# A change to a kernel

A Trainium2 kernel in raw Bass. Each change is traced through the code before it is run; then its result is given, and at the end why.

## The inputs

From the reference program:

~~~python
D_MODEL = 1024
BATCH = 1
SEQ = 256
DEPTH = 2
GRID_W = 64
CTX_LEN = 256
N_MIXERS = 2
N_A_LAYERS = (DEPTH + 1) // 2
N_B_LAYERS = DEPTH // 2
D_FF = 2816
N_MOD = 9
EPS = 1e-6
ROPE_BASE = 10000.0
Q_BLOCK = 128
NEG_INF = -1e30
A_HEADS = 8
A_HEAD_DIM = 64
A_V_DIM = 2 * A_HEAD_DIM
A_QKV_COLS = 3 * A_HEADS * A_V_DIM
A_WIDTH = A_HEADS * A_V_DIM
B_Q_HEADS = 16
B_KV_HEADS = 4
B_HEAD_DIM = 64
B_GROUP = B_Q_HEADS // B_KV_HEADS
B_QKV_COLS = (B_Q_HEADS + 2 * B_KV_HEADS) * B_HEAD_DIM
B_WIDTH = B_Q_HEADS * B_HEAD_DIM
WINDOW = 128
BAND_BLOCK = 128
HEAD_DIM = 64
NORM_EPS = 1e-6
RWKV_HEADS = 8
RWKV_WIDTH = RWKV_HEADS * HEAD_DIM
RWKV_DECAY_RANK = 64
RWKV_ICLR_RANK = 64
RWKV_GATE_RANK = 128
RWKV_GN_EPS = 64e-5
NSA_Q_HEADS = 8
NSA_KV_GROUPS = 2
NSA_CMP_LEN = 32
NSA_CMP_STRIDE = 16
NSA_CMP_HIDDEN = 256
NSA_SEL_BLOCK = 64
NSA_SEL_TOPN = 16
NSA_WINDOW = 512
NSA_FORCE_SCORE = 1e9
SWA_Q_HEADS = 8
SWA_KV_HEADS = 2
SWA_WINDOW = 128
REL_BUCKETS = 32
PEER_HEADS = 8
def setup_inputs(seed=0):
    out = dict(first_inputs(seed))
    for name, value in second_inputs(seed + 1).items():
        if name != "x":
            out[name + "_2"] = value
    return out
def setup_inputs(seed=0):
    import zlib
    import numpy as np
    out = dict(_drawn_inputs(seed))
    spreads = {}
    factors = {'b_q_gain': 6.371,
     'b_k_gain': 6.087,
     'b_sink': 8.0,
     'ln2_w_2': 3.203,
     'lnf_w_2': 2.844,
     'rwkv_k_k_2': 4.841,
     'rwkv_ln_w_2': 4.67,
     'rwkv_ln_b_2': 4.17,
     'nsa_pe_k_2': 7.796,
     'swa_sinks_2': 7.122}
    for name, (base, spread) in spreads.items():
        noise = np.random.default_rng([zlib.crc32(name.encode()), seed]).standard_normal(out[name].shape)
        drawn = base * np.exp(spread * noise) if base else spread * noise
        out[name] = __import__('jax').numpy.asarray(drawn.astype(out[name].dtype))
    for name, factor in factors.items():
        out[name] = (out[name] * factor).astype(out[name].dtype)
    return out
~~~

## The kernel

This version passes the check below. Parts that the changes do not touch are left out, as marked.

~~~python
import math
from contextlib import ExitStack
import numpy as np
import concourse.bass as bass
from concourse import mybir
P = 128
F32 = mybir.dt.float32
F32R = mybir.dt.float32r
U32 = mybir.dt.uint32
I32 = mybir.dt.int32
ALU = mybir.AluOpType
ACT = mybir.ActivationFunctionType
AX = mybir.AxisListType.X
D = 1024
DC = D // P
LAT, CTX = 256, 256
TOK = LAT + CTX
FF = 2816
FC = FF // P
NMOD = 9
# ... lines 21 to 30 left out
CH = 64
GN_EPS = 64e-5
DECAY = -math.exp(-0.5)
N_CMP, CMP_LEN, CMP_STRIDE = 15, 32, 16
PEER_H, PEER_K, NKEYS = 8, 16, 128
# ... lines 36 to 38 left out
W_TILE = 16
W_SLOTS = 3
GROUP = W_TILE // 2
SPLITS = 4
HALF = FC // 2
HALF_GROUPS = HALF * (2 * DC + DC) // GROUP
GATED_GROUPS = 2 * HALF * DC // GROUP
ABREAST = 4
assert GROUP == DC
IN = dict(rw=0, nq=1792, nkc=2304, nvc=2432, nks=2560, nvs=2688, nkw=2816, nvw=2944, ngate=3072,
# ... lines 49 to 54 stand in the diff
        if len(plan) % W_TILE + width > W_TILE:
            while len(plan) % W_TILE:
                plan.append(None)
        plan.append((name, layer, row, col, width))
        plan.extend(["+"] * (width - 1))
    def align():
        while len(plan) % W_TILE:
            plan.append(None)
    def ffn(which, layer):
# ... lines 64 to 73 stand in the diff
                        add(f"ffn_{which}_wi", layer, k * P, half * FF + j * P)
            for m in range(DC):
                for f in range(part, part + HALF):
                    add(f"ffn_{which}_wo", layer, f * P, m * P)
    def square(name, layer, cols, rows=D, abreast=1):
# ... lines 79 to 87 left out
    for half in range(2):
# ... lines 89 to 134 left out
    while len(plan) % W_TILE:
        plan.append(None)
# ... lines 137 to 146 stand in the diff
W_TILES = len(PLAN) // W_TILE
def columns(widths):
    at, out = 0, {}
# ... lines 150 to 153 left out
VEC_AT, N_VEC = columns([
    ("ada_b", 2 * NMOD * DC), ("a_q_gain", 1), ("a_k_gain", 1), ("a_subln", 1), ("b_q_gain", 1),
    ("b_k_gain", 1), ("ln1", 2 * DC), ("ln2", 2 * DC), ("lnf", DC), ("mu", 2 * 14), ("w0", 2 * RC), ("a0", 2 * RC),
    ("k_k", 2 * RC), ("k_a", 2 * RC), ("r_k", 2 * RC), ("ln_w", 2 * RC), ("ln_b", 2 * RC), ("pe_k", 2 * 16),
# ... lines 158 to 166 stand in the diff
    n = np.maximum(dist, 0)
    nf = np.maximum(n, 16).astype(np.float32)
    large = 16 + (np.log(nf / 16) / math.log(128 / 16) * 16).astype(np.int32)
    return np.where(n < 16, n, np.minimum(large, 31))
def constants():
    c = np.zeros((P, N_CONST), np.float32)
    def put(name, a):
        at, w = CONST_AT[name]
        c[:, at:at + w] = np.asarray(a, np.float32).reshape(P, w)
# ... lines 176 to 181 stand in the diff
    for m in range(P):
        if m % 32 < 16:
            rot[m + 16, m] = -1
# ... lines 185 to 207 left out
    put("iota", np.tile(np.arange(PEER_K), (P, 1)))
    fold = np.zeros((4, 2, N_CMP + 1, 2, N_CMP), np.float32)
# ... lines 210 to 212 left out
    put("carry", np.tile(np.arange(LAT) % CH != 0, (P, 1)))
    put("eps", np.full((P, 1), EPS))
    put("gn_eps", np.full((P, 1), GN_EPS))
    oh = np.zeros((33, 2, OH), np.float32)
    dist = 255 - np.arange(OH)
    for n, last in enumerate((256, 128)):
        oh[t5_bucket(dist), n, np.arange(OH)] = 1
        oh[32, n] = np.where((dist >= 0) & (dist < last), 0, NEG)
# ... lines 221 to 223 left out
    def __init__(self, sem, unit=1):
        self.sem, self.unit, self.seen = sem, unit, {}
    def due(self, eng, n=1):
        self.seen[id(eng)] = self.seen.get(id(eng), 0) + n
        return self.unit * self.seen[id(eng)]
class Ring:
    def __init__(self, full, free, bufs):
        self.full, self.free, self.bufs = full, free, bufs
        self.claimed, self.taken = 0, 0
    def given_back(self, n=1):
        return max(self.claimed + n - len(self.bufs), 0)
    def filled(self, n=1):
        return self.taken + n
    def coming(self):
        return self.bufs[self.claimed % len(self.bufs)]
    def claim(self):
        self.claimed += 1
        return self.bufs[(self.claimed - 1) % len(self.bufs)]
# ... lines 242 to 248 stand in the diff
            return ctx.enter_context(nc.semaphore(name))
        def sb(name, shape, dt=F32):
            return ctx.enter_context(nc.sbuf_tensor(name, shape, dt))
        def signal(name, unit=1):
            return Signal(sem(name), unit)
        def ring(name, bufs):
            return Ring(sem(name + "_full"), sem(name + "_free"), bufs)
        xT = sb("xT", [P, DC, TOK])
        hT = sb("hT", [P, DC, TOK])
        wt = sb("wt", [P, W_SLOTS, W_TILE * P])
        ada_t = sb("ada_t", [P, 2, D])
        cst = sb("cst", [P, N_CONST])
        vec = sb("vec", [P, N_VEC])
        mod = sb("mod", [P, 2, NMOD * DC, 2])
        silu_cc = sb("silu_cc", [P, 2, D])
        rstd = sb("rstd", [P, TOK])
        small = sb("small", [P, 64])
        mini = sb("mini", [P, 784])
        with ExitStack() as split:
            def part(name, *shape):
                return split.enter_context(nc.sbuf_tensor(name, [P, *shape], F32R))
# ... lines 270 to 280 left out
        ps = ctx.enter_context(nc.psum_tensor("ps", [P, 8, 512], F32))
        def const(name, i=0, w=None):
            at, width = CONST_AT[name]
            w = w or width
            return cst[:, at + i * w:at + (i + 1) * w]
        def v(name, i=0, w=1):
            at = VEC_AT[name][0] + i
# ... lines 288 to 294 stand in the diff
            def __call__(self, *shape):
                n = int(np.prod(shape))
                a = arena[:, self.at:self.at + n]
                self.at += n
# ... lines 299 to 302 left out
                return a.rearrange(f"p ({' '.join(names)}) -> p {' '.join(names)}",
# ... lines 304 to 310 stand in the diff
        cond_loaded = sem("cond_loaded")
        silu_done = sem("silu_done")
        mod_set = sem("mod_set")
        sq_ready = signal("sq_ready")
# ... lines 315 to 318 left out
        sum_ready = signal("sum_ready")
# ... lines 320 to 322 left out
        D_ = ring("psd", [ps[:, i, :] for i in range(4)])
        A_ = ring("psa", [ps[:, 4 + i, :] for i in range(4)])
# ... lines 325 to 340 left out
        class Weights:
            def __init__(self, pe):
                self.pe, self.at, self.owed, self.tile = pe, 0, 0, None
            def next(self, *key, width=1):
                while PLAN[self.at] in (None, "+"):
                    self.at += 1
                assert PLAN[self.at] == (*key, width), (PLAN[self.at], key, width)
                tile, b = divmod(self.at, W_TILE)
                if self.tile != tile:
                    self.pe.wait_ge(w_full[tile % W_SLOTS], 16 * (tile // W_SLOTS + 1))
                    if self.tile is not None:
                        self.owed += 1
                    self.tile = tile
                self.at += 1
                return wt[:, tile % W_SLOTS, b * P:(b + width) * P]
# ... lines 356 to 358 left out
            def wait_for(self, *key):
                tile = PLAN.index((*key, 1)) // W_TILE
                self.pe.wait_ge(w_full[tile % W_SLOTS], 16 * (tile // W_SLOTS + 1))
# ... lines 362 to 372 left out
        def make_mm(pe, W):
            def mm(o, lhsT, rhs, start=True, stop=True, inc=None, **kw):
                ins = pe.matmul(o, lhsT, rhs, start=start, stop=stop, **kw)
                if inc is not None:
                    ins.then_inc(inc, 1)
                elif W.owed and not start:
                    ins.then_inc(w_free, 1)
                    W.owed -= 1
                return ins
            return mm
        def pe_project(pe, W, mm, name, l, cols, T, ring_of, src, parts_ready=False):
# ... lines 384 to 392 left out
        def pe_norm(pe, mm, T):
            pe.wait_ge(A_.free, A_.given_back())
            bank = A_.claim()
            for k in range(DC):
                pe.wait_ge(sq_ready.sem, sq_ready.due(pe))
                mm(bank[:, 0:T], ones, hT[:, k, 0:T], k == 0, k == DC - 1, A_.full if k == DC - 1 else None)
        def act_part(act, k, T, sq=hT):
            act.wait_ge(res_ready.sem, res_ready.due(act))
            act.activation(sq[:, k, 0:T], xT[:, k, 0:T], ACT.Square).then_inc(part_ready.sem, 1)
        def dve_part(dve, step, k, T, sq=hT, total=None):
# ... lines 403 to 407 left out
            if k == DC - 2:
                part_ready.due(dve)
                dve.sem_inc(sum_ready.sem, 1)
# ... lines 411 to 415 left out
        def pe_parts(pe, mm, T, idle=0):
            pe.wait_ge(A_.free, A_.given_back())
            bank = A_.claim()
            pe.wait_ge(sum_ready.sem, sum_ready.due(pe))
# ... lines 420 to 435 left out
            step(act.activation(out_, out_, ACT.Exp, scale=-0.5))
# ... lines 437 to 443 stand in the diff
            for k in range(DC):
                dve.scalar_tensor_tensor(out=hT[:, k, 0:T], in0=xT[:, k, 0:T], scalar=v(gain, first + k),
                                         in1=rstd[:, 0:T], op0=ALU.mult, op1=ALU.mult).then_inc(h_ready.sem, 1)
        def modulate(act, l, which, T, k):
# ... lines 448 to 452 left out
        def dve_residual(dve, step, m, l, which, T, last, nxt=None):
# ... lines 454 to 469 left out
            else:
# ... lines 471 to 479 stand in the diff
        split_ring = ring("split", [(w_hi[:, i], w_lo[:, i]) for i in range(SPLITS)])
        w_hi_ready = signal("w_hi_ready")
        h_hi_ready = signal("h_hi_ready")
        raw_ready = signal("raw_ready")
        def groups_of(name, layer, cols, col=0):
            first = PLAN.index((name, layer, 0, col, 1))
            assert first % W_TILE == 0
            return range(first // GROUP, first // GROUP + cols // P * DC // GROUP)
        def raw_group(g):
            return wt[:, (g // 2) % W_SLOTS, (g % 2) * GROUP * P:(g % 2 + 1) * GROUP * P]
        class SplitHi:
            def __init__(self, act, groups, begun=0, ahead=SPLITS):
                self.act, self.left = act, list(groups)[begun:]
                for _ in range(ahead - begun):
                    self.ahead()
            def ahead(self):
                if self.left:
                    g = self.left.pop(0)
                    self.act.wait_ge(w_full[(g // 2) % W_SLOTS], 16 * (g // 2 // W_SLOTS + 1))
                    self.act.wait_ge(split_ring.free, split_ring.given_back())
                    hi, _ = split_ring.claim()
                    self.act.activation(hi, raw_group(g), ACT.Copy).then_inc(w_hi_ready.sem, 1)
        split_done = [0]
        class SplitLo:
            def __init__(self, dve, step, groups, begun=0, ahead=SPLITS, kept=None):
                self.dve, self.step, self.left, self.kept = dve, step, list(groups)[begun:], kept
                for _ in range(ahead - begun):
                    self.ahead()
            def ahead(self):
                if self.left:
                    g = self.left.pop(0)
                    self.dve.wait_ge(w_hi_ready.sem, w_hi_ready.due(self.dve))
                    hi, lo = split_ring.bufs[split_done[0] % SPLITS]
# ... lines 513 to 519 stand in the diff
            return [*groups, *(following[:BEGUN] if following else ())]
        class SplitWeights:
            def __init__(self, pe, W):
                self.pe, self.W, self.group, self.owed = pe, W, None, 0
            def next(self, *key, width=1):
                W = self.W
                while PLAN[W.at] in (None, "+"):
                    W.at += 1
                assert PLAN[W.at] == (*key, width), (PLAN[W.at], key)
                group, b = divmod(W.at, GROUP)
                if self.group != group:
                    self.pe.wait_ge(split_ring.full, split_ring.filled())
                    self.bufs = split_ring.take()
                    if self.group is not None:
                        self.owed += 1
                    self.group = group
                W.at += 1
                return [w[:, b * P:(b + width) * P] for w in self.bufs]
            def mm(self, o, pairs, start, stop, inc):
                for i, (a, b) in enumerate(pairs):
                    ins = self.pe.matmul(o, a, b, start=start and i == 0, stop=stop and i == len(pairs) - 1)
                if inc is not None:
                    ins.then_inc(inc, 1)
                elif self.owed and not start:
                    ins.then_inc(split_ring.free, 1)
                    self.owed -= 1
# ... lines 546 to 548 left out
        def keep_on(pe, bank, n):
            for _ in range(n):
                pe.matmul(bank, ones, cst[:, 0:512], start=True, stop=True)
        def three(a, b):
# ... lines 553 to 559 stand in the diff
                return hi
            for k in range(DC - 1):
# ... lines 562 to 570 stand in the diff
            for i in range(0, len(columns), 2):
                ws = [high(k, c, bank) for c, _, bank in columns[i:i + 2]]
                if i == 0:
                    pe.wait_ge(h_ready.sem, h_ready.due(pe))
                for hi, (_, r, bank) in zip(ws, columns[i:i + 2]):
                    SW.mm(bank[:, 0:T], ((hi, h_lo[:, k, 0:T]),), False, True, r.full)
        def pe_split_project(pe, SW, name, cols, T, r, abreast=0, before=lambda k: None):
            if abreast:
                pe.wait_ge(r.free, r.given_back(abreast))
                pe_by_chunk(pe, SW, [(c, r, r.claim()) for c in cols[:abreast]], T, lambda k, c: (name, 0, k * P, c),
                            before)
            for c in cols[abreast:]:
                pe.wait_ge(r.free, r.given_back())
                bank = r.claim()
                for k in range(DC):
                    SW.mm(bank[:, 0:T], three(SW.next(name, 0, k * P, c), h_parts(k, 0, T)), k == 0, k == DC - 1,
                          r.full if k == DC - 1 else None)
        def pool_ada(pool, blocks):
# ... lines 589 to 624 stand in the diff
                    if m // DC in (1, 4, 7):
                        step(dve.tensor_scalar(a, a, 1.0, None, ALU.add))
                    elif m // DC in (2, 8):
                        step(dve.tensor_scalar(a, a, 0.5, None, ALU.mult))
        def dve_low(dve, k, T):
            dve.wait_ge(h_hi_ready.sem, h_hi_ready.due(dve))
            dve.tensor_tensor(h_lo[:, k, 0:T], hT[:, k, 0:T], h_hi[:, k, 0:T].bitcast(F32),
# ... lines 632 to 663 stand in the diff
            for k in range(DC):
                act.wait_ge(xn_ready.sem, xn_ready.due(act))
                for r in range(T // LAT):
                    seg = slice(r * LAT, (r + 1) * LAT)
# ... lines 668 to 673 left out
        def dve_split_norm(dve, step, groups, l, sub, T, abreast=False):
            weights = SplitLo(dve, step, groups, BEGUN, BEGUN)
            dve.wait_ge(rstd_ready.sem, rstd_ready.due(dve))
            for k in range(DC + 2):
                if k < DC:
                    if k == DC - 1:
                        dve_scaled(dve, step, k, T, l, sub)
                    dve.tensor_tensor(hT[:, k, 0:T], hT[:, k, 0:T], rstd[:, 0:T], ALU.mult).then_inc(xn_ready.sem, 1)
# ... lines 682 to 693 left out
        hid_hi_ready = signal("hid_hi_ready")
        silu_ring = ring("silu", [hT[:, i, :] for i in range(3)])
# ... lines 696 to 710 stand in the diff
                        pe.wait_ge(r.free, r.given_back())
                        bank = r.claim()
# ... lines 713 to 716 left out
                for m in range(DC):
                    pe.wait_ge(D_.free, D_.given_back())
                    bank = D_.claim()
                    for f in range(HALF):
                        if m == 0:
                            pe.wait_ge(hid_ready.sem, hid_ready.due(pe))
                        w = SW.next(f"ffn_{which}_wo", l, (part + f) * P, m * P)
# ... lines 724 to 738 stand in the diff
                act.wait_ge(silu_ring.free, silu_ring.given_back())
                bank, s = A_.take(), silu_ring.claim()
                step(act.activation(s[:, 0:T], bank[:, 0:T], ACT.Silu))
                act.sem_inc(A_.free, 1)
                act.sem_inc(silu_ring.full, 1)
            def hidden(j):
                act.wait_ge(raw_ready.sem, raw_ready.due(act))
                act.activation(hid_hi[:, j, 0:T], hid_raw[:, 0:T], ACT.Copy).then_inc(hid_hi_ready.sem, 1)
# ... lines 747 to 765 left out
        def dve_ffn(dve, step, which, l, sub, T, following, ada=(), nxt=None, first=False):
            ada = 2 * ABREAST * [[]] + spread(ada, 2 * HALF_GROUPS - 2 * ABREAST - 4) + 4 * [[]]
            groups = with_next(ffn_groups(which, l), following)
# ... lines 769 to 809 left out
        def pe_heads(pe, SW, mm, name, cols):
            n = len(cols)
            for i in range(n + 2):
# ... lines 813 to 816 left out
                if 1 <= i <= n:
# ... lines 818 to 820 left out
                    mm(A_.claim(), bones, sq).then_inc(A_.full, 1)
                if i >= 2:
# ... lines 823 to 825 left out
                    mm(D_.claim()[:, 0:LAT], const("rot"), qn).then_inc(D_.full, 1)
        def act_heads(act, step, n, weights):
            for i in range(n + 1):
                if i < n:
# ... lines 830 to 834 left out
                    act.activation(raw, bank, ACT.Copy).then_inc(raw_ring.full, 1)
# ... lines 836 to 865 left out
                    step(dve.tensor_tensor(outs[i][:, 0:LAT], qn, const("cos"), ALU.mult))
# ... lines 867 to 871 left out
                    step(dve.tensor_tensor(tmp_a[:, 0:LAT], bank[:, 0:LAT], const("sin"), ALU.mult))
# ... lines 873 to 887 left out
        def act_a_qkv(act, step):
            weights = act_split_norm(act, A_QKV, 0, 1, TOK)
            act_heads(act, step, 16, weights)
# ... lines 891 to 896 stand in the diff
                      [a_gain] * 8 + [v("a_k_gain")] * 8, weights)
            for half in range(2):
                for _ in range(DC // 2):
                    weights.ahead()
                for t in range(4):
                    dve.wait_ge(D_.full, D_.filled())
                    bank = D_.take()
                    dve.tensor_copy(vA[:, t, half * 512:(half + 1) * 512], bank).then_inc(D_.free, 1)
# ... lines 905 to 933 left out
        SA, SB, SN = Attention("a"), Attention("b"), Attention("n")
        def keys_of(q):
            return (0, TOK) if q < QT else (LAT, TOK)
        def pe_a_attend(pe, W, mm):
            n = len(A_UNITS)
            for i in range(n + LAG + 1):
                if i < n:
# ... lines 941 to 945 left out
                    for c in range(2):
                        r = slice(c * HD, (c + 1) * HD)
                        mm(s[:, c, 0:k1 - k0], qT[r, h, q * P:(q + 1) * P], kT[r, h, k0:k1],
                           inc=SA.scored if c else None)
# ... lines 950 to 957 left out
                if i > LAG:
# ... lines 959 to 962 left out
                    pe.wait_ge(SA.kept, u + 1)
# ... lines 964 to 969 left out
        def act_a_attend(act):
            n = len(A_UNITS)
            for i in range(n + LAG):
                if i >= LAG:
# ... lines 974 to 977 left out
                    act.activation(turned[u % 4][:, 0:w // P, :],
                                   turn_banks[u % 2][:, 0:w].rearrange("p (a b) -> p a b", b=P),
                                   ACT.Copy).then_inc(SA.kept, 1)
# ... lines 981 to 1021 left out
        def pe_a_out(pe, W, mm):
            SW = SplitWeights(pe, W)
            def head_sum(h):
                if h < A_HEADS:
                    pe.wait_ge(A_.free, A_.given_back())
                    pe.wait_ge(sqo_ring.full, sqo_ring.filled())
                    mm(A_.claim(), ones, sqo_ring.take()).then_inc(A_.full, 1)
# ... lines 1029 to 1244 left out
        def pool_load_bias(pool):
            pool.wait_ge(f_copied.sem, f_copied.due(pool))
            by_row = bass.AP(by_query.tensor, P - 1, [[16 * OH - 1, P], [OH, 16], [1, 3 * P]])
# ... lines 1248 to 1272 left out
        LATER = [(name, t) for name in ("ka", "br", "kr") for t in range(2)]
# ... lines 1274 to 1367 left out
                step(dve.tensor_tensor_scan(lcum[:, m], const("carry"), ld[:, m], 0.0, ALU.mult, ALU.add))
# ... lines 1369 to 1398 left out
        def pe_rwkv_core(pe, W, mm, l):
            def gram(a, b, t):
                pe.wait_ge(D_.free, D_.given_back(2))
                banks = [D_.claim() for _ in range(2)]
                for u in range(4):
                    for c in range(2):
                        x = slice(t * P + c * CH, t * P + (c + 1) * CH)
                        for g, r in enumerate(ROWS):
                            mm(banks[g][ROWS[c], u * CH:(u + 1) * CH], a[r, u, x], b[r, u, x],
                               inc=D_.full if u == 3 and c else None)
# ... lines 1409 to 1415 left out
            coming = list(LATER)
# ... lines 1417 to 1444 left out
            for t in range(2):
# ... lines 1446 to 1450 left out
                for u in range(4):
                    for g in range(2):
                        f = slice((2 * u + g) * HD, (2 * u + g + 1) * HD)
                        for c, r in enumerate(ROWS):
                            mm(banks[c][ROWS[g], u * CH:(u + 1) * CH], atok[r, t, f], XT[t][g][r, u, :],
                               inc=A_.full if u == 3 and g else None)
# ... lines 1457 to 1598 left out
                mm(banks[m][:, LAT:2 * LAT], const("centre"), y_[:, m], inc=centred.sem)
# ... lines 1600 to 1697 left out
        K_ = ring("nsa_k", [ps[:, 4 + i, :] for i in range(3)])
# ... lines 1699 to 2060 left out
        def pe_merge(pe, W, mm, l):
# ... lines 2062 to 2086 left out
            for m in range(DC):
                if m == DC - 1:
                    pe.wait_ge(A_.free, A_.given_back())
                    first = A_.claim()
# ... lines 2091 to 2140 left out
            for x in range(2):
                mm(bank[:, x * P:(x + 1) * P], qc[:, x * P:(x + 1) * P], W.standing("peer_subkeys", l, 0, x * P),
                   inc=A_.full if x else None)
# ... lines 2144 to 2296 left out
        HEADS = [(t, h) for t in range(QT) for h in range(PEER_H)]
# ... lines 2298 to 2362 left out
        def act_peer_query(act, step, w=LAT):
# ... lines 2364 to 2383 left out
        def act_peer(act, step, l):
# ... lines 2385 to 2399 left out
            for i, (t, h) in enumerate(HEADS):
# ... lines 2401 to 2406 left out
                for s in range(h * PEER_K, (h + 1) * PEER_K):
# ... lines 2408 to 2413 left out
                    act.activation(diag[n % DIAGS], ident, ACT.Copy, scale=a[:, 1:2]).then_inc(diag_ready.sem, 1)
# ... lines 2415 to 2454 left out
        def dve_numbers(dve, step, l, t, h, first, n):
# ... lines 2456 to 2469 left out
            at = h * PEER_K + first
            step(dve.tensor_tensor(experts[:, t, at:at + n], digit[:, 0, some], digit[:, 1, some], ALU.add))
            dve.sem_inc(experts_ready.sem, 1)
        def dve_first_experts(dve, step, l):
            sq, half = [P, PEER_K, PEER_K], PEER_K // 2
# ... lines 2475 to 2510 left out
        def dve_peer(dve, step, l, base):
# ... lines 2512 to 2516 left out
            for i, (t, h) in enumerate(HEADS):
                coming = dve_experts(dve, step, l, *HEADS[i + 2]) if i + 2 < len(HEADS) else iter(())
# ... lines 2519 to 2542 left out
        def _(pe):
            W = Weights(pe)
            mm = make_mm(pe, W)
            def b_out():
# ... lines 2547 to 2549 left out
                keep_on(pe, D_.coming(), 4)
# ... lines 2551 to 2557 stand in the diff
                lambda: pe_a_attend(pe, W, mm),
# ... lines 2559 to 2585 left out
        def _(act):
            step = Stepper(act, act_chain)
            def b_out():
                load_ln_exp(act)
                weights = SplitHi(act, with_next(groups_of("b_w_o", 0, D), ffn_groups("post", 1)), ahead=1)
                for k in range(DC):
                    act.activation(h_hi[:, k, 0:LAT], oB[:, k, :], ACT.Copy).then_inc(h_hi_ready.sem, 1)
# ... lines 2593 to 2669 left out
                if n not in RUN_ON:
                    end_phase(dve)
# ... lines 2672 to 2677 stand in the diff
                    pool_a_attend(pool)
                if n == 6:
                    pool.dma_start(oh_sb, onehots).then_inc(oh_loaded.sem, 16)
# ... lines 2681 to 2685 left out
                    pool_copy_bias(pool)
# ... lines 2687 to 2693 stand in the diff
                    pool_ada(pool, ADA_PRE1)
# ... lines 2695 to 2697 left out
                if n not in RUN_ON:
# ... lines 2699 to 2708 stand in the diff
            sp.wait_ge(phase_done, 4 * max(phases.values()))
            sp.dma_start(out, hT[:, :, 0:LAT]).then_inc(out_done.sem, 16)
            sp.wait_ge(out_done.sem, 16)
def pack(inputs):
# ... lines 2713 to 2720 left out
    vecs = np.zeros((P, N_VEC), np.float32)
    def put(name, a):
        at, w = VEC_AT[name]
        vecs[:, at:at + w] = a.reshape(P, w)
# ... lines 2725 to 2730 left out
    for name, key in (("ln1", "ln1_w_2"), ("ln2", "ln2_w_2"), ("lnf", "lnf_w_2"), ("mu", "rwkv_mu_2"),
                      ("w0", "rwkv_w0_2"), ("a0", "rwkv_a0_2"), ("k_k", "rwkv_k_k_2"), ("k_a", "rwkv_k_a_2"),
                      ("r_k", "rwkv_r_k_2"), ("ln_w", "rwkv_ln_w_2"), ("ln_b", "rwkv_ln_b_2")):
        put(name, rows(g[key]))
    for name, key in (("pe_k", "nsa_pe_k_2"), ("pe_v", "nsa_pe_v_2")):
# ... lines 2736 to 2750 left out
    for n, e in enumerate(PLAN):
        if isinstance(e, tuple):
            name, l, r, c, width = e
            b = arrays[name][l, r:r + P, c:c + width * P]
# ... lines 2755 to 2766 stand in the diff
    import concourse.bacc as bacc
# ... lines 2768 to 2777 left out
~~~

## The check

Each version is built for the chip and then run in the instruction-level simulator with its race detector on. The run must end, and the outputs must be finite and agree with the reference within bounds. A version can fail by a data race, a semaphore race, a deadlock, NaN or inf, wrong values, a read of memory that it has not written, or a refusal by the build. The simulator fills memory that was never written with NaN and refuses most reads of bytes that still belong to an earlier tile.

## Change 1, to the kernel above

~~~diff
--- before.py
+++ after.py
@@ -49,6 +49,9 @@
           sq=3096, sk=3608, sv=3736, gates=3864)
 MIX_ORDER = (12, 13, 4, 5, 6, 7, 0, 1, 2, 3, 8, 9, 10, 11)
 AFTER_MIX = {6: "rwkv_wa", 0: "rwkv_g2"}
+def ABREAST_OF(which, layer):
+    columns = [(half, j) for j in range(ABREAST) for half in range(2)]
+    return columns[:-1] if (which, layer) == ("pre", 0) else columns
 def weight_plan():
     plan = []
     def add(name, layer, row, col, width=1):
@@ -64,10 +67,15 @@
         align()
         for part in range(0, FC, HALF):
             if part == 0:
+                columns = ABREAST_OF(which, layer)
                 for k in range(DC):
-                    for j in range(ABREAST):
-                        for half in range(2):
-                            add(f"ffn_{which}_wi", layer, k * P, half * FF + j * P)
+                    for half, j in columns:
+                        add(f"ffn_{which}_wi", layer, k * P, half * FF + j * P)
+                    while len(plan) % GROUP:
+                        plan.append(None)
+                if len(columns) < 2 * ABREAST:
+                    for k in range(DC):
+                        add(f"ffn_{which}_wi", layer, k * P, FF + (ABREAST - 1) * P)
             for j in range(part or ABREAST, part + HALF):
                 for half in range(2):
                     for k in range(DC):
@@ -137,10 +145,10 @@
     return plan
 PLAN = weight_plan()
 ADA_BLOCKS = NMOD * DC
-ADA_HELD = 11
+STRIP_BUFS = 5
+STRIPS_BEFORE = {0: (0,), 1: (1, 2), 2: (3, 4), 3: (5,), 4: (6, 7)}
 def spread(items, places):
     return [items[len(items) * p // places:len(items) * (p + 1) // places] for p in range(places)]
-ADA_FIRST = [(0, i * DC + k) for k in range(DC) for i in range(2)]
 ADA_PRE0 = [(0, m) for m in range(2 * DC, ADA_BLOCKS)]
 ADA_POST0 = [(1, m) for m in range(6 * DC)]
 ADA_PRE1 = [(1, m) for m in range(6 * DC, ADA_BLOCKS)]
@@ -158,9 +166,10 @@
     ("pe_v", 2 * 16), ("b_sink", B_HEADS), ("swa_sink", 2 * 8), ("lambda", 4 * HD), ("rel", 16)])
 LEVELS = 6
 CONST_AT, N_CONST = columns([
-    ("ident", P), ("ones", P), ("bones", P), ("centre", P), ("rot", P), ("sel", 2 * P), ("cos", LAT), ("sin", LAT),
+    ("ones", P), ("eps", 1), ("gn_eps", 1), ("strips", 2), ("ident", P), ("bones", P), ("centre", P), ("rot", P), ("sel", 2 * P), ("cos", LAT), ("sin", LAT),
     ("level", LEVELS * CH), ("before", CH), ("same", CH), ("upto", P), ("window", QT * TOK), ("cmp", QT * N_CMP),
-    ("iota", PEER_K), ("carry", LAT), ("fold", 2 * N_CMP), ("eps", 1), ("gn_eps", 1)])
+    ("iota", PEER_K), ("carry", LAT), ("fold", 2 * N_CMP)])
+N_FIRST = CONST_AT["ident"][0]
 OH = 512
 OH_AT, N_OH = columns([("nsa", OH), ("swa", OH)])
 def t5_bucket(dist):
@@ -176,6 +185,7 @@
     i, j = np.arange(P)[:, None], np.arange(P)[None, :]
     put("ident", i == j)
     put("ones", np.ones((P, P)))
+    put("strips", i % 32 == np.arange(2)[None, :])
     put("bones", i // HD == j // HD)
     put("centre", (i == j) - (i // HD == j // HD) / np.float32(HD))
     rot = np.zeros((P, P))
@@ -242,7 +252,7 @@
     def take(self):
         self.taken += 1
         return self.bufs[(self.taken - 1) % len(self.bufs)]
-def model_kernel(nc, wstream, adastream, cond, vecs, consts, onehots, tokens, peer_uv, out):
+def model_kernel(nc, wstream, adastream, adafirst, cond, cond_cols, vecs, consts, onehots, tokens, peer_uv, out):
     ctx = ExitStack()
     with ctx:
         def sem(name):
@@ -288,7 +298,6 @@
             return vec[:, at:at + w]
         ident, ones, bones = const("ident"), const("ones"), const("bones")
         eps = const("eps")
-        FIRST_LOADS = 3
         class Carve:
             def __init__(self, at=0):
                 self.at = at
@@ -304,7 +313,12 @@
                                    **dict(zip(names[1:], shape[1:])))
         scratch = nc.dram_tensor("bias_by_distance", (16, OH), F32, kind="Internal").ap()
         by_query = nc.dram_tensor("bias_by_query", (P, 16 * OH), F32, kind="Internal").ap()
-        loaded = signal("loaded", 16)
+        ones_loaded, vec_loaded, cst_loaded = sem("ones_loaded"), sem("vec_loaded"), sem("cst_loaded")
+        cols_loaded, cols_ready = sem("cols_loaded"), sem("cols_ready")
+        tok_loaded = [sem(f"tok_loaded{i}") for i in range(2)]
+        strip_loaded = [sem(f"strip_loaded{i}") for i in range(STRIP_BUFS)]
+        strip_full, strip_copied = signal("strip_full"), signal("strip_copied")
+        strip_added = signal("strip_added")
         w_full = [sem(f"w_full{i}") for i in range(W_SLOTS)]
         w_free = sem("w_free")
         phase_done = sem("phase_done")
@@ -437,7 +451,10 @@
         def act_squares(act, step, T):
             load_ln_exp(act)
             for k in range(DC):
+                if k % (DC // 2) == 0:
+                    act.wait_ge(tok_loaded[k // (DC // 2)], 16)
                 act.activation(hT[:, k, 0:T], xT[:, k, 0:T], ACT.Square).then_inc(sq_ready.sem, 1)
+            act.wait_ge(ones_loaded, 16)
             act_parts(act, step, T)
         def dve_norm(dve, T, gain, first):
             dve.wait_ge(rstd_ready.sem, rstd_ready.due(dve))
@@ -471,9 +488,12 @@
                 ins.then_inc(D_.free, 1)
         SPLIT_END = 2 * DC * TOK + 2 * SPLITS * GROUP * P
         A0 = Carve(SPLIT_END)
-        ada_held = [A0(D) for _ in range(ADA_HELD)]
+        strip_w = [A0(DC, 2 * P) for _ in range(STRIP_BUFS)]
+        A0(D)
         ada_junk = A0(D)
-        held_full = [sem(f"held_full{i}") for i in range(ADA_HELD)]
+        strip_parts = mini[:, 0:2 * P]
+        cols = mini[:, 4 * P:6 * P].rearrange("p (k c) -> p k c", c=32)
+        strip_bank = ps[:, 3, :]
         ada_full = [sem(f"ada_full{i}") for i in range(2)]
         ada_free = sem("ada_free")
         ada_loaded, ada_worked = [0], [0]
@@ -513,7 +533,7 @@
                     split_done[0] += 1
                     self.step(self.dve.tensor_tensor(lo, raw_group(g), hi.bitcast(F32), ALU.subtract))
                     self.dve.sem_inc(split_ring.full, 1)
-                    if g % 2 and g != self.kept:
+                    if (g % 2 or self.left and self.left[0] > g + 1) and g != self.kept:
                         self.dve.sem_inc(w_free, 1)
         BEGUN = 2
         def with_next(groups, following):
@@ -553,7 +573,7 @@
             return (a[0], b[0]), (a[0], b[1]), (a[1], b[0])
         def h_parts(k, t0, t1):
             return h_hi[:, k, t0:t1], h_lo[:, k, t0:t1]
-        def pe_by_chunk(pe, SW, columns, T, key, before=lambda k: None):
+        def pe_by_chunk(pe, SW, columns, T, key, before=lambda k: None, amid=lambda k: None, behind=lambda k: None):
             def high(k, c, bank):
                 hi, lo = SW.next(*key(k, c))
                 SW.mm(bank[:, 0:T], ((hi, h_hi[:, k, 0:T]), (lo, h_hi[:, k, 0:T])), k == 0, False, None)
@@ -562,9 +582,11 @@
                 before(k)
                 pe.wait_ge(h_hi_ready.sem, h_hi_ready.due(pe))
                 ws = [high(k, c, bank) for c, _, bank in columns]
+                amid(k)
                 pe.wait_ge(h_ready.sem, h_ready.due(pe))
                 for hi, (_, _, bank) in zip(ws, columns):
                     SW.mm(bank[:, 0:T], ((hi, h_lo[:, k, 0:T]),), False, False, None)
+                behind(k)
             k = DC - 1
             before(k)
             pe.wait_ge(h_hi_ready.sem, h_hi_ready.due(pe))
@@ -589,36 +611,20 @@
             for l, m in blocks:
                 n = ada_loaded[0]
                 ada_loaded[0] += 1
-                if n < ADA_HELD:
-                    pool.dma_start(ada_held[n], adastream[l * ADA_BLOCKS + m]).then_inc(held_full[n], 16)
-                else:
-                    i = n - ADA_HELD
-                    if i >= 2:
-                        pool.wait_ge(ada_free, ADA_HELD + i - 1)
-                    pool.dma_start(ada_t[:, i % 2, :], adastream[l * ADA_BLOCKS + m]).then_inc(ada_full[i % 2], 16)
+                if n >= 2:
+                    pool.wait_ge(ada_free, n - 1)
+                pool.dma_start(ada_t[:, n % 2, :], adastream[l * ADA_BLOCKS + m]).then_inc(ada_full[n % 2], 16)
         def dve_ada(dve, step, blocks):
             for l, m in blocks:
                 n = ada_worked[0]
                 ada_worked[0] += 1
-                if n < ADA_HELD:
-                    w = ada_held[n]
-                    dve.wait_ge(held_full[n], 16)
-                else:
-                    i = n - ADA_HELD
-                    w = ada_t[:, i % 2, :]
-                    dve.wait_ge(ada_full[i % 2], 16 * (i // 2 + 1))
+                w = ada_t[:, n % 2, :]
+                dve.wait_ge(ada_full[n % 2], 16 * (n // 2 + 1))
                 for r, product in ((0, ada_junk), (1, w)):
                     step(dve.tensor_tensor_reduce(product, w, silu_cc[:, r, :], 1.0, 0.0, ALU.mult, ALU.add,
                                                   mod[:, l, m, r:r + 1]))
                 dve.sem_inc(ada_free, 1)
-                if (l, m) in ADA_FIRST:
-                    a, b = mod[:, l, m, :], v("ada_b", l * ADA_BLOCKS + m)
-                    if m < DC:
-                        step(dve.tensor_scalar(a, a, b, None, ALU.add))
-                    else:
-                        step(dve.tensor_scalar(a, a, b, 1.0, ALU.add, ALU.add))
-                        dve.sem_inc(mod_set, 1)
-                elif m % DC == DC - 1:
+                if m % DC == DC - 1:
                     a = mod[:, l, m + 1 - DC:m + 1, :]
                     bias = v("ada_b", l * ADA_BLOCKS + m + 1 - DC, DC).unsqueeze(2).to_broadcast([P, DC, 2])
                     step(dve.tensor_tensor(a, a, bias, ALU.add))
@@ -632,32 +638,79 @@
                               ALU.subtract).then_inc(h_ready.sem, 1)
         def dve_xn(dve, k, T):
             dve.tensor_tensor(hT[:, k, 0:T], xT[:, k, 0:T], rstd[:, 0:T], ALU.mult).then_inc(xn_ready.sem, 1)
+        def pe_strip(pe, mm, i):
+            pe.wait_ge(mod_set, i)
+            pe.wait_ge(strip_loaded[i % STRIP_BUFS], 16 * (i // STRIP_BUFS + 1))
+            for k in range(DC):
+                r = slice(k % 4 * 32, k % 4 * 32 + 32)
+                mm(strip_bank[r, 0:2 * P], cols[:, k, :], strip_w[i % STRIP_BUFS][:, k, :], k < 4, k >= 4,
+                   strip_full.sem if k == DC - 1 else None)
+        def pe_strip_sum(pe, mm):
+            pe.wait_ge(strip_copied.sem, strip_copied.due(pe))
+            for half in range(2):
+                mm(strip_bank[:, 2 * P + 2 * half:2 * P + 2 * half + 2], strip_parts[:, half * P:(half + 1) * P],
+                   const("strips"), inc=strip_added.sem if half else None)
+        def act_strip(act, step):
+            act.wait_ge(strip_full.sem, strip_full.due(act))
+            step(act.activation(strip_parts, strip_bank[:, 0:2 * P], ACT.Copy))
+            act.sem_inc(strip_copied.sem, 1)
+        def dve_strip(dve, step, i):
+            dve.wait_ge(strip_added.sem, strip_added.due(dve))
+            at = strip_bank[:, 2 * P:2 * P + 4]
+            dve.tensor_scalar(mod[:, 0, i, :], at[:, 0:2], v("ada_b", i), None, ALU.add)
+            step(dve.tensor_scalar(mod[:, 0, DC + i, :], at[:, 2:4], v("ada_b", DC + i), 1.0, ALU.add, ALU.add))
+            dve.sem_inc(mod_set, 1)
+        def pe_first_norm(pe, mm, T):
+            for _ in range(16):
+                pe.matmul(D_.coming()[:, 0:P], ones, ones, start=True, stop=True)
+            pe.wait_ge(A_.free, A_.given_back())
+            bank = A_.claim()
+            pe.wait_ge(sum_ready.sem, sum_ready.due(pe))
+            mm(bank[:, 0:T], ones, rstd[:, 0:T], True, False)
+            pe.wait_ge(sq_ready.sem, sq_ready.due(pe, DC))
+            mm(bank[:, 0:T], ones, hT[:, DC - 1, 0:T], False, True, A_.full)
+            pe.wait_ge(cols_ready, 1)
+            for i in range(2):
+                pe_strip(pe, mm, i)
+                pe_strip_sum(pe, mm)
         def dve_first_norm(dve, step, groups, T):
-            dve.wait_ge(silu_done, 1)
-            dve.wait_ge(loaded.sem, loaded.due(dve, FIRST_LOADS))
-            dve_ada(dve, step, ADA_FIRST[:4])
-            weights = SplitLo(dve, step, groups, ahead=1)
+            for k in range(1, DC - 1):
+                dve.wait_ge(sq_ready.sem, sq_ready.due(dve, 2 if k == 1 else 1))
+                step(dve.tensor_tensor(rstd[:, 0:T], hT[:, 0, 0:T] if k == 1 else rstd[:, 0:T], hT[:, k, 0:T], ALU.add))
+            dve.sem_inc(sum_ready.sem, 1)
             dve.wait_ge(rstd_ready.sem, rstd_ready.due(dve))
             dve_xn(dve, 0, T)
+            dve.wait_ge(vec_loaded, 16)
+            dve_strip(dve, step, 0)
+            weights = SplitLo(dve, step, groups, ahead=1)
             dve_xn(dve, 1, T)
+            dve_strip(dve, step, 1)
             for k in range(DC):
-                if 2 <= k + 1 < DC:
-                    dve_ada(dve, step, ADA_FIRST[2 * k + 2:2 * k + 4])
-                    dve_xn(dve, k + 1, T)
                 dve_low(dve, k, T)
                 if k < DC - 1:
                     weights.ahead()
+                if k + 2 < DC:
+                    dve_xn(dve, k + 2, T)
+                    dve_strip(dve, step, k + 2)
+            dve.wait_ge(silu_done, 1)
             return weights
         def act_first_norm(act, step, groups, T):
             act_squares(act, step, T)
-            weights = SplitHi(act, groups, 0, BEGUN)
+            act_strip(act, step)
+            weights = SplitHi(act, groups, 0, 1)
+            act_strip(act, step)
+            weights.ahead()
             for k in range(DC):
                 act.wait_ge(xn_ready.sem, xn_ready.due(act))
                 act.wait_ge(mod_set, k + 1)
                 step(modulate(act, 0, 0, T, k))
                 act.activation(h_hi[:, k, 0:T], hT[:, k, 0:T], ACT.Copy).then_inc(h_hi_ready.sem, 1)
+                if k + 2 < DC:
+                    act_strip(act, step)
                 if k < DC - BEGUN:
                     weights.ahead()
+            act.wait_ge(cond_loaded, 16)
+            act.activation(silu_cc[:, :, :], silu_cc[:, :, :], ACT.Silu).then_inc(silu_done, 1)
             return weights
         def act_split_norm(act, groups, l, sub, T, abreast=False):
             weights = SplitHi(act, groups, BEGUN, BEGUN)
@@ -696,15 +749,24 @@
         hid_raw = hT[:, 3, :]
         A_QKV, B_QKV = groups_of("a_w_qkv", 0, 3 * D), groups_of("b_w_qkv", 0, D + 512)
         def ffn_groups(which, l):
-            return groups_of(f"ffn_{which}_wi", l, 3 * FF)
+            return groups_of(f"ffn_{which}_wi", l, 3 * FF + (2 * ABREAST - len(ABREAST_OF(which, l))) * P)
         def pe_ffn(pe, W, mm, which, l, T, idle=0, first=False):
             SW = SplitWeights(pe, W)
             if first:
-                pe_norm(pe, mm, T)
+                pe_first_norm(pe, mm, T)
             for r in (A_, D_):
                 pe.wait_ge(r.free, r.given_back(ABREAST))
-            abreast = [(half * FF + j * P, r, r.claim()) for j in range(ABREAST) for half, r in ((0, A_), (1, D_))]
-            pe_by_chunk(pe, SW, abreast, T, lambda k, c: (f"ffn_{which}_wi", l, k * P, c))
+            abreast = [(half * FF + j * P, r, r.claim()) for half, j in ABREAST_OF(which, l) for r in ((A_, D_)[half],)]
+            key = lambda k, c: (f"ffn_{which}_wi", l, k * P, c)
+            if first:
+                pe_by_chunk(pe, SW, abreast, T, key, amid=lambda k: k + 2 < DC and pe_strip(pe, mm, k + 2),
+                            behind=lambda k: k + 2 < DC and pe_strip_sum(pe, mm))
+                bank = D_.claim()
+                for k in range(DC):
+                    w = SW.next(*key(k, FF + (ABREAST - 1) * P))
+                    SW.mm(bank[:, 0:T], three(w, h_parts(k, 0, T)), k == 0, k == DC - 1, D_.full if k == DC - 1 else None)
+            else:
+                pe_by_chunk(pe, SW, abreast, T, key)
             for part in range(0, FC, HALF):
                 for j in range(part or ABREAST, part + HALF):
                     for half, r in ((0, A_), (1, D_)):
@@ -724,15 +786,16 @@
                         SW.mm(bank[:, 0:T], three(w, (hid_hi[:, f, 0:T], hid_lo[:, f, 0:T])), f == 0, f == HALF - 1,
                               D_.full if f == HALF - 1 else None)
             SW.close()
+            if first:
+                pe.wait_ge(cst_loaded, 16)
             pe_parts(pe, mm, T, idle)
         def added_at(g):
             return [m for m in range(DC) if ((m + 1) * HALF - 1) // GROUP == g % HALF_GROUPS - GATED_GROUPS]
         def act_ffn(act, step, which, l, sub, T, following, first=False):
             groups = with_next(ffn_groups(which, l), following)
             if first:
-                act.wait_ge(cond_loaded, 16)
-                act.activation(silu_cc[:, :, :], silu_cc[:, :, :], ACT.Silu).then_inc(silu_done, 1)
-                act.wait_ge(loaded.sem, loaded.due(act, FIRST_LOADS))
+                act.wait_ge(cols_loaded, 16)
+                act.activation(cols, cols, ACT.Silu).then_inc(cols_ready, 1)
             weights = act_first_norm(act, step, groups, T) if first else act_split_norm(act, groups, l, sub, T, True)
             def silu():
                 act.wait_ge(A_.full, A_.filled())
@@ -891,6 +954,7 @@
             for _ in range(2 * DC // 2):
                 weights.ahead()
         def dve_a_qkv(dve, step):
+            dve.wait_ge(cst_loaded, 16)
             step(dve.tensor_scalar(a_gain, v("a_q_gain"), SCALE, None, ALU.mult))
             weights = dve_split_norm(dve, step, A_QKV, 0, 1, TOK)
             dve_heads(dve, step, [qT[:, i] for i in range(8)] + [kT[:, i] for i in range(8)],
@@ -2551,7 +2615,7 @@
                 pe_split_project(pe, SW, "b_w_o", range(0, D, P), LAT, D_, 4)
                 SW.close()
                 pe_parts(pe, mm, LAT, 4)
-            pe.wait_ge(loaded.sem, loaded.due(pe, FIRST_LOADS))
+            pe.wait_ge(ones_loaded, 16)
             stages = [
                 lambda: pe_ffn(pe, W, mm, "pre", 0, TOK, 4, True),
                 lambda: pe_a_qkv(pe, W, mm),
@@ -2672,6 +2736,7 @@
         @block.gpsimd
         def _(pool):
             step = Stepper(pool, pool_chain)
+            pool.wait_ge(strip_loaded[(DC - 1) % STRIP_BUFS], 16 * ((DC - 1) // STRIP_BUFS + 1))
             pool.dma_start(silu_cc[:, :, :], cond).then_inc(cond_loaded, 16)
             for n in range(N_STAGES):
                 if n == 2:
@@ -2687,7 +2752,7 @@
                 if n == 10:
                     pool_load_bias(pool)
                 if n == 0:
-                    pool_ada(pool, ADA_FIRST + ADA_PRE0)
+                    pool_ada(pool, ADA_PRE0)
                 if n == 4:
                     pool_ada(pool, ADA_POST0)
                 if n == 5:
@@ -2699,10 +2764,21 @@
                     end_phase(pool)
         @block.sync
         def _(sp):
-            sp.dma_start(vec[:, :], vecs).then_inc(loaded.sem, 16)
-            sp.dma_start(cst[:, :], consts).then_inc(loaded.sem, 16)
-            sp.dma_start(xT[:, :, :], tokens).then_inc(loaded.sem, 16)
+            sp.dma_start(cst[:, 0:N_FIRST], consts[:, 0:N_FIRST]).then_inc(ones_loaded, 16)
+            sp.dma_start(mini[:, 4 * P:6 * P], cond_cols).then_inc(cols_loaded, 16)
+            for i in range(2):
+                half = slice(i * DC // 2, (i + 1) * DC // 2)
+                sp.dma_start(xT[:, half, :], tokens[:, half, :]).then_inc(tok_loaded[i], 16)
+            sp.dma_start(vec[:, :], vecs).then_inc(vec_loaded, 16)
             for n in range(W_TILES):
+                for i in STRIPS_BEFORE.get(n, ()):
+                    if i >= STRIP_BUFS:
+                        sp.wait_ge(strip_full.sem, i - STRIP_BUFS + 1)
+                    buf = i % STRIP_BUFS
+                    sp.dma_start(strip_w[buf], adafirst[i].rearrange("p (k c) -> p k c", c=2 * P)
+                                 ).then_inc(strip_loaded[buf], 16)
+                if n == W_SLOTS:
+                    sp.dma_start(cst[:, N_FIRST:], consts[:, N_FIRST:]).then_inc(cst_loaded, 16)
                 if n >= W_SLOTS:
                     sp.wait_ge(w_free, n - W_SLOTS + 1)
                 sp.dma_start(wt[:, n % W_SLOTS, :], wstream[n]).then_inc(w_full[n % W_SLOTS], 16)
@@ -2755,12 +2831,18 @@
             t, at = divmod(n, W_TILE)
             w[t, :, at * P:at * P + b.shape[1]] = b
     ada = np.asarray(g["ada_w"]).reshape(2, D, ADA_BLOCKS, P).transpose(0, 2, 3, 1).reshape(2 * ADA_BLOCKS, P, D)
+    by_row = np.asarray(g["ada_w"])[0].reshape(DC, P, NMOD, DC, P)
+    first = by_row[:, :, :2].transpose(3, 1, 0, 2, 4).reshape(DC, P, DC * 2 * P)
+    cond_cols = np.zeros((P, DC, 32), np.float32)
+    for i, name in enumerate(("c", "c_ctx")):
+        cond_cols[:, :, i] = np.asarray(g[name]).reshape(DC, P).T
     cond = np.broadcast_to(np.stack([np.asarray(g["c"]).reshape(D), np.asarray(g["c_ctx"]).reshape(D)]), (P, 2, D))
     tok = np.concatenate([np.asarray(g["x"])[0], np.asarray(g["ctx"])[0]], 0)
     tokens = np.ascontiguousarray(tok.T.reshape(DC, P, TOK).transpose(1, 0, 2))
     c, oh = constants()
     return {
-        "wstream": w, "adastream": np.ascontiguousarray(ada), "cond": np.ascontiguousarray(cond), "vecs": vecs, "consts": c, "onehots": oh, "tokens": tokens,
+        "wstream": w, "adastream": np.ascontiguousarray(ada), "adafirst": np.ascontiguousarray(first), "cond": np.ascontiguousarray(cond),
+        "cond_cols": cond_cols.reshape(P, DC * 32), "vecs": vecs, "consts": c, "onehots": oh, "tokens": tokens,
         "peer_uv": np.concatenate([np.asarray(g["peer_u_2"]), np.asarray(g["peer_v_2"])], 2).reshape(2 * EXPERTS, 2 * D),
     }
 def kernel(**inputs):
~~~

### Trace

1. Hunks in order.
- `ABREAST_OF`, plan: layer-0 "pre" has 7 abreast columns, a pad per k, then column (1,3) alone.
- `STRIP_BUFS`, `STRIPS_BEFORE`; `ADA_HELD` and `ADA_FIRST` go.
- Const order, `strips`, `N_FIRST`.
- Arguments `adafirst`, `cond_cols`; split load semaphores, strip signals.
- `act_squares` waits on tokens and `ones_loaded`.
- Arena: five strips, a filler, `ada_junk`; `mini` holds parts and cols; `strip_bank` is PSUM bank 3.
- `SplitLo` frees a tile at a gap.
- `pe_by_chunk` hooks.
- `pool_ada`/`dve_ada` use `ada_t` only.
- Strip functions and first-norm bodies.
- `ffn_groups`, `pe_ffn`, `act_ffn`.
- `cst_loaded` waits; PE `ones_loaded`.
- Pool and SP loads; `pack`.

2. Plan arithmetic. `columns[:-1]` drops (1,3), leaving four half-0 and three half-1 columns. Each k writes 7 blocks and one None, so k fills group k, groups 0 to 7. The extra column fills group 8 with 8 blocks. The total becomes 67 groups instead of 66, and `3 * FF + 1 * P` gives 67. `SplitWeights.next` skips None before `divmod(W.at, GROUP)`, so PE lands on the same groups. Closed.

3. Does the odd count lose a tile release? Group 66 sits alone in tile 33. `groups_of` asserts tile alignment, so the following list would start at 68. At g=66, `self.left[0]` is 68 > 67, and `w_free` is incremented. For g=0, left[0]=1 is not > 1, so nothing is doubled.

4. Are there enough `ahead()` calls for the 67th group? `act_first_norm` makes 1+1+6=8 splits and `dve_first_norm` 1+7=8, as many as before. The remaining calls are in lines 747-765 and 769-809, left out; `ahead` does nothing once `left` is empty, so surplus calls are harmless, but the count is not visible. This remains a risk, not a finding.

5. Bank use. Norm claims A_ bank ps4; abreast then claims four A_ banks after `A_.free` reaches 1+4-4=1. D_ claims banks 0, 1, 2, leaving ps3 for strips; the warming matmuls use D_ bank 0 on the same engine. Group 8 later claims bank 3, covered by the earlier `given_back(ABREAST)`. Could DVE still read strip 7 there? `dve_strip(7)` increments `mod_set` to 8, ACT waits for 8 before h_hi[7], and PE waits for that h_hi before leaving chunk 7. Ordered.

6. Strip matmul: lhsT `cols[:, k, :]` is [128,32], moving is [128,256], output is rows 32*(k%4). k=0..3 start, one per quadrant; k=4..7 add. The Trainium skill's PSUM page limits a first matmul's clearing to the bank and the quadrants written, so k=1 does not clear quadrant 0. The TensorE page also lists output start partitions 0/32/64/96 as column tiles. The sum matmul has start=True, clearing bits in all quadrants, but only after strip data has been copied; the next strip starts afresh.

7. Strip handshake. i=0: PE waits `mod_set`≥0, `strip_loaded[0]`≥16; strip_full becomes 1; ACT copies, strip_copied 1; PE sums; strip_added 1; DVE writes mod[0] and mod[8], mod_set 1. i=1 waits `mod_set`≥1, so PE cannot write bank 3 while DVE reads. `strip_parts` is rewritten by ACT only after strip_full=2, behind PE's first sum. i=7 waits mod_set 7 and `strip_loaded[2]`≥32. The unstepped first `tensor_scalar` is ahead of the stepped one on the FIFO DVE, which supplies the following `mod_set`.

8. Can these waits cycle? ACT after strip 1 splits group 1, then handles k=0 (xn 0, mod_set 1). PE high(0) needs group 0's lo and h_hi 0, then strip 2 needs mod_set 2; DVE gives both before waiting in `dve_low(0)`. DVE then splits lo 1, does xn 2, waits strip_added 3; ACT's copy 2 precedes its group-2 split; PE sum 2 follows `dve_low(0)`. The middle k=2 splits group 4 with free≥1, given at PE's k=1. The last split k=5, group 7, needs free 4, given at PE's k=4. k=6, 7 have no strip. No cycle.

9. SP order. n=3: strip 5 waits strip_full 1, then rest of cst, then tile 3 on w_free 1 (DVE lo of group 1). n=4: strips 6, 7 wait strip_full 2, 3; strip 2 is PE's k=0, needing tile 0 only. Strip 6 is needed at k=4, after tile 3, first needed when ACT splits group 6 at its k=4, behind its copy of strip 6. Pool waits `strip_loaded[2]`≥32, which only strips 2 and 7 can reach, strip 7 issuing after strip 2 was used. Closed.

10. Norm sum. DVE k=1 waits sq_ready 2, k=6 waits 7; rstd sums hT 0..6; PE adds `ones` on rstd and on hT[7] after sq_ready 8. Eight squares counted once.

11. Sources of bytes. `first` is (m,p,k,n,c), so `strip_w[:, k, n*128+c]` matches row k*128+p. `cond_cols` puts c and c_ctx in 0 and 1, zeros elsewhere, and Silu keeps those zero. `strips` sums p%32==0 and 1 over four quadrants. Biases are columns i and DC+i, scale plus 1. Correct.

12. Removed `loaded` waits. DVE waits `vec_loaded` before `ada_b`; xT is ordered through rstd_ready; PE waits `cst_loaded` before `pe_parts`, whose idle matmuls may read cst[:,0:512]; DVE waits at a_qkv. `load_ln_exp` now precedes `ones_loaded`; its body is left out. silu_cc: ACT waits cond, DVE waits `silu_done` before `dve_ada`.

13. Space: 5*2048+1024+1024=12288 words, equal to 12*1024 before. `pool_ada` waits ada_free n-1, two buffers. `mini` use to 768 of 784 fits; strip reads by PE precede later arena writers through the abreast full signals.

14. Weighing. No printed line breaks. The riskiest new access is PE's writes to bank 3 beside ACT and DVE, closed by `pe.wait_ge(mod_set, i)`. The unseen `ahead` count is the main remaining doubt, and would show as a hang. A pass is expected.

Verdict before the run: it passes the check (chance of passing: 69 in 100).

### Result

The version passed the check. It also gave the right result on a Trainium2 chip.

## Why change 1 passed

A near version deadlocked:

~~~text
DeadlockException: Deadlock detected!
simulate(): machine quiescent with 11 timeline(s) still parked — deadlock:
  Core 0: PE waits for SP, SP waits for PE.
  Core 0: PE is stuck at I-12583 (EventSemaphore, just before kernel.py:389): w_full2 (Sem117) is 1072 and must be >= 1088. SP I-43610 (DMACopy, kernel.py:2784) would add 16, but SP is stuck at it; 19 more instructions would add to it.
  Core 0: SP is stuck at I-43610 (DMACopy, kernel.py:2784): w_free (Sem118) is 200 and must be >= 201. PE I-12643 (Matmult, kernel.py:389) would add 1, but comes 49 instructions after I-12583, where PE is stuck; 60 more instructions would add to it.
[cut]
~~~

From that version to this one:

~~~diff
--- before.py
+++ after.py
@@ -534,5 +534,5 @@
                     self.step(self.dve.tensor_tensor(lo, raw_group(g), hi.bitcast(F32), ALU.subtract))
                     self.dve.sem_inc(split_ring.full, 1)
-                    if g % 2 and g != self.kept:
+                    if (g % 2 or self.left and self.left[0] > g + 1) and g != self.kept:
                         self.dve.sem_inc(w_free, 1)
         BEGUN = 2
~~~

The place most likely to break is the release of weight tiles. `ABREAST_OF` drops one column for ("pre", 0), and the pads make that list 67 groups instead of 66. Group 66 is even and is alone in tile 33; the next list starts at group 68, since `groups_of` asserts tile alignment. The old test `g % 2` never frees such a tile. The new clause does: at g = 66 `self.left[0]` is 68, greater than 67, so `w_free` is incremented once. At other even groups `self.left[0]` is g + 1 and nothing is freed twice.

The near version differs only in that clause. Its SP is stuck with `w_free` at 200, needing 201. By `sp.wait_ge(w_free, n - W_SLOTS + 1)` that is n = 203. PE waits for `w_full2` at 1088 = 16 * 68, which is also tile 203. The count is one short, as one unreleased tile predicts. PE's next release, I-12643, comes 49 instructions after the wait. The missing release acts much later than tile 33, likely because two of three slots suffice until PE needs a further tile before its next release.

The deciding rule, one `w_free` increment per tile consumed, comes from the code; the message confirms it.

The trace in hindsight. The forecast was right. Step 3 decided it: group 66 alone in tile 33, next group 68, one release. Recounted: 352 + 176 blocks are 66 groups, plus 8 pad entries make 67; the split counts 8 and 8, the strip waits, and 12288 words also hold. Step 4 left the `ahead` count open because lines 747-765 and 769-809 are left out; the passing run settles that it suffices in the simulator, and the correct chip run agrees. Step 12 left the body of `load_ln_exp` unseen. Step 3 did not say that a lost release would hang SP and PE only much later.

To carry over. When a change makes a weight list end halfway through a tile, check that the rule releasing tiles by group parity still gives exactly one `w_free` per tile. A lost release may hang only many tiles later.
